# A change to a kernel

A Trainium2 kernel in raw Bass. Each change is traced through the code before it is run; then its result is given, and at the end why.

## The inputs

From the reference program:

~~~python
D_MODEL = 2048
BATCH = 1
SEQ = 256
DEPTH = 1
PLE_DIM = 256
A_HEADS = 16
A_KV_GROUPS = 4
A_REP = A_HEADS // A_KV_GROUPS
HEAD_DIM = 64
A_WIDTH = A_HEADS * HEAD_DIM
A_KV_WIDTH = A_KV_GROUPS * HEAD_DIM
CMP_LEN = 32
CMP_STRIDE = 16
CMP_RATIO = CMP_LEN // CMP_STRIDE
SEL_BLOCK = 64
SEL_TOP_N = 16
WINDOW = 512
Q_BLOCK = 128
FORCE_BONUS = 1000.0
B_WIDTH = D_MODEL // 2
B_GROUPS = 8
B_GROUP_DIM = B_WIDTH // B_GROUPS
B_CHUNK = 128
N_BRANCHES = 2
NEG = -1e30
EPS = 1e-6
IN_SPLITS = [A_WIDTH,
             6 * A_KV_WIDTH,
             3 * A_HEADS,
             A_WIDTH,
             2 * B_WIDTH,
             B_WIDTH,
             N_BRANCHES * D_MODEL]
IN_WIDTH = int(sum(IN_SPLITS))
SPLIT_IDX = [int(c) for c in np.cumsum(IN_SPLITS)[:-1]]
POOL_WIDTH = D_MODEL // 2
POOL_WINDOWS = (2, 4, 8, 16)
POOL_GROUP = POOL_WIDTH // len(POOL_WINDOWS)
LRU_WIDTH = D_MODEL // 2
LRU_HEADS = 8
LRU_HEAD_DIM = LRU_WIDTH // LRU_HEADS
CONV_WIDTH = 4
LRU_C = 8.0
def setup_inputs(seed=0):
    out = dict(first_inputs(seed))
    for name, value in second_inputs(seed + 1).items():
        if name != "x":
            out[name + "_2"] = value
    return out
def setup_inputs(seed=0):
    import zlib
    import numpy as np
    out = dict(_drawn_inputs(seed))
    spreads = {}
    factors = {'cmp_pe_k': 8.0,
     'cmp_w1_k': 2.703,
     'cmp_w2_k': 2.749,
     'cmp_pe_v': 3.517,
     'ln_v_g': 4.116,
     'ln_v_b': 25.263,
     'sgu_b': 3.284,
     'norm1_g_2': 2.744,
     'pool_b_2': 13.698,
     'pool_scale_2': 9.995,
     'gate_a_b_2': 64.0,
     'gate_x_b_2': 53.425,
     'norm_f_g_2': 21.89,
     'conv_b_2': 6.515,
     'norm2_g_2': 24.775}
    for name, (base, spread) in spreads.items():
        noise = np.random.default_rng([zlib.crc32(name.encode()), seed]).standard_normal(out[name].shape)
        drawn = base * np.exp(spread * noise) if base else spread * noise
        out[name] = __import__('jax').numpy.asarray(drawn.astype(out[name].dtype))
    for name, factor in factors.items():
        out[name] = (out[name] * factor).astype(out[name].dtype)
    return out
~~~

## The kernel

This version passes the check below. Parts that the changes do not touch are left out, as marked.

~~~python
from contextlib import ExitStack
import numpy as np
import concourse.bass as bass
from concourse import mybir
P = 128
TOK = 256
HALVES = TOK // P
D = 2048
KT = D // P
HEADS, GROUPS, HD = 16, 4, 64
REP = HEADS // GROUPS
A_WIDTH = HEADS * HD
B_WIDTH = D // 2
BT = B_WIDTH // P
CMP_LEN, CMP_STRIDE = 32, 16
# ... lines 16 to 23 left out
PEER_HEADS, KEYS, TOPK = 8, 128, 16
# ... lines 25 to 37 left out
PANEL = 2 * P
UNITS = 4
UNIT_KT = KT // 2
QUARTERS = 4
QUARTER_KT = KT // QUARTERS
# ... lines 43 to 46 left out
def section_starts():
    start, at = 0, {}
    for name, (panels, _) in SECTIONS.items():
        at[name] = start
        start += panels
    return at, start
STARTS, PANELS = section_starts()
STAGES = {name: n for n, name in enumerate(("h", "branches", "merged", "x1", "z2", "y", "z3"))}
# ... lines 55 to 65 left out
def vec_columns():
    at, col = {}, 0
    for name, rows in VEC_A + VEC_B:
        at[name] = (col, rows)
        col += rows
    return at, col
VEC_AT, VEC_COLS = vec_columns()
VEC_B_ROWS = VEC_COLS - P
ONCE = (
    "x_in", "x_in1", "vec_in", "sgu_in", "cmp_in", "pnat_in", "xnat_in", "wple_in", "blk2_in", "keys_in", "bc2_in", "bcf_in",
    "out_done",
    "ident_ready", "ones_ready", "dist_ready", "half_ready", "zero_ready", "pad_zeroed", "wt_ready",
    "small_t", "vecs_ready", "xss_ready", "xn_ready", "xt_done",
    "xh_ready", "x_ready", "sum_ready", "ss_done", "rt_ready",
    "kv_evac", "gl_ready", "gates_ready", "vall_ready", "keys_doubled",
    "kab_ready", "hid_done", "hid_tanh", "hid_ready", "kc_done", "kc_ready", "kcdup_done", "kcpad_ready",
    "vsum_ready", "xc_ready", "vsq_ready", "vrt_ready", "vg_ready", "y_ready", "sv_done",
    "sgu_t", "sgu_t_evac", "ob_ready", "pt_ready", "xt2_done", "xt2_ready",
# ... lines 84 to 90 stand in the diff
    "pt_done", "pts_ready", "pv_done", "o_free", "up_done", "x1_ready", "tg_looped", "pg_done", "x2_ready", "h2_ready", "sq_step",
    "top_ready", "ex_done", "idx_ready", "inner_ready", "gel_done", "w_ready",
    "u_used", "v_used", "v_added", "diag_ready", "dve_step", "act_step", "pool_step", "uz_step", "soft_step", "top_step", "gel_step",
)
AHEAD = 4
VALUES = (3, 5)
V_SLOTS, V_LEAD = 8, 4
U_SLOTS, U_AHEAD = 8, 6
SCORED = 4
def build(nc, T, out):
    f32, f32r, u32 = mybir.dt.float32, mybir.dt.float32r, mybir.dt.uint32
    ACT, ALU, AX = mybir.ActivationFunctionType, mybir.AluOpType, mybir.AxisListType
    ctx = ExitStack()
    with ctx:
        def sb(name, shape, dt=f32):
            return ctx.enter_context(nc.sbuf_tensor(name, shape, dt))
        S = {n: ctx.enter_context(nc.semaphore(n)) for n in ONCE + LOOPED}
# ... lines 108 to 118 left out
        RK = sb("RK", [P, 6144])
        RZ = sb("RZ", [P, 12352])
        RG = sb("RG", [P, 4096])
        SM = sb("SM", [P, 4424])
        def view(region, at, *dims):
            n = int(np.prod(dims))
            v = region[:, at:at + n]
# ... lines 126 to 130 left out
        xnat0 = view(RZ, 0, HALVES, D)
        xsq = [view(RG, 2048, D), view(RK, 0, D)]
# ... lines 133 to 153 left out
        xnat1 = view(RK, 2048, HALVES, D)
# ... lines 155 to 157 left out
        wple = view(RZ, 8256, 2, D)
# ... lines 159 to 177 left out
        g2bc = view(RG, 2048, D)
        qp = view(RZ, 8256, KT, TOK)
        znat = view(RZ, 4160, HALVES, D)
        ROWS = HALVES * PEER_HEADS
        scores = view(RK, 0, ROWS, 2, KEYS)
        row = view(RK, 4608, 2, KEYS)
        row2 = view(RK, 4864, 2, KEYS)
        cand = view(RK, 5120, TOPK, TOPK)
        cand2 = view(RK, 5376, TOPK, TOPK)
        diag = view(RK, 5632, 4, P)
        qlow, qhigh = (view(RZ, 8256 + D * n, D) for n in range(2))
        def raw_unit(j, u):
            return raw[:, 2 * ((STARTS["wq"] + j) % 2) + u].rearrange("p k n -> p (k n)")
        EARLY = [SM[:, 0:D], SM[:, D:2 * D], znat[:, 1, :], qhigh, SM[:, 0:D], SM[:, D:2 * D], znat[:, 1, :], qlow,
                 raw_unit(6, 0), SM[:, 0:D], raw_unit(6, 1), SM[:, D:2 * D], znat[:, 1, :], raw_unit(7, 0), qlow, raw_unit(7, 1)]
        EARLY_DOTS = {4: 1, 5: 2, 6: 3, 7: 4, 9: 5, 11: 6, 12: 7, 14: 8}
# ... lines 194 to 204 stand in the diff
            if k < 8:
                return vbuf[k], v_landed[k], (ROWS - 1) * 32 + 16
            if k < 12:
                return ubuf[k - 8], u_landed[k - 8], ROWS * 32 + 16
            return vbuf[k - 12], v_landed[k - 12], (ROWS - 1) * 32 + 32
        stage = view(RZ, 0, HALVES, D)
        ident = sb("ident", [P, P])
        identh = sb("identh", [P, P])
        vecA = view(RZ, 11264, P)
        vecB = RZ[0:VEC_B_ROWS, 11392:11392 + P]
        glT = RZ[0:3 * HEADS, 11520:11520 + TOK]
        w2bd = view(RZ, 11776, 2, P)
        dup = view(RZ, 12032, 2, P)
        ones = sb("ones", [P, P])
        half = sb("half", [P, 2])
        eps = sb("eps", [P, 2])
        dist = view(SM, 0, 800)
        cmask = view(SM, 800, 32)
        slopes = view(SM, 832, HEADS)
        slcur = view(SM, 848, REP)
        gates = view(SM, 852, HEADS, 6)
        lruC = gates[:].rearrange("p h s -> p (h s)")[:, 0:8 * BT]
        gcur = view(SM, 948, REP, 6)
        vecs = view(SM, 972, VEC_COLS)
        hid = view(SM, 1196, 2, 2 * NC_BLOCKS)
        kcT = view(SM, 1256, 2, NCP)
        kcpad = view(SM, 1288, 2, GROUPS, NCP)
        qcur = view(SM, 1416, 2, TOK)
        vcur = view(SM, 1928, 5, HD)
        rs1 = view(SM, 1928, TOK)
        th = view(SM, 2888, 2, PANEL * 2)
        hidt, hidn = (th[:, n, 0:2 * P].rearrange("p (s e) -> p s e", s=2) for n in range(2))
        def span_rows(s):
            return slice(32 * s, 32 * s + SPANS)
        gin = view(SM, 3912, PANEL * 2)
# ... lines 240 to 248 left out
        ti_u = sb("ti_u", [P, 2, TOPK], u32)
        ti_f = sb("ti_f", [P, 2, TOPK])
        top = sb("top", [P, 2, TOPK])
        pos = sb("pos", [P, TOPK], u32)
        posab = sb("posab", [P, 2, TOPK], u32)
        posf = sb("posf", [P, 2, TOPK])
        pick = sb("pick", [P, 2, TOPK])
        expf = sb("expf", [P, TOPK])
        idxu = sb("idxu", [P, 2, TOPK], u32)
        idxv = sb("idxv", [P, 2, TOPK], u32)
        nm = sb("nm", [P, 2])
        eg = sb("eg", [P, 2, TOPK])
        es = sb("es", [P, 2])
        er = sb("er", [P, 2])
        act = sb("act", [P, 2, TOPK])
        asq = sb("asq", [P, TOPK])
        ain = sb("ain", [P, 2, TOPK])
# ... lines 266 to 271 stand in the diff
        ssq = sb("ssq", [P, 4])
        PS = ctx.enter_context(nc.psum_tensor("PS", [P, 4096], f32))
        def bank(b, n=1):
            return PS[:, 512 * b:512 * (b + n)]
        def tiles2(b):
            return bank(b).rearrange("p (t n) -> p t n", t=2)
        firsts = bank(2)[:, 2 * P:], bank(2)[:, 0:2 * P]
        seconds = bank(3), bank(7)
        cmps = bank(6)[:, TOK:TOK + 4 * NCP].rearrange("p (s n) -> p s n", s=2)
        pT_ = bank(4, 2)
        pO = bank(6)[:, 0:TOK]
        def vec(name, n=None):
            c, rows = VEC_AT[name]
            return vecs[:, c:c + rows] if n is None else vecs[:, c + n:c + n + 1]
        def dview(a):
            return a.rearrange("(k p) n -> p k n", p=P)
        x_v = T["x"][0].rearrange("(h p) d -> p h d", p=P)
# ... lines 289 to 306 left out
            def do(self, ins):
                self.n += 1
                ins.then_inc(self.sem, 1)
                self.eng.wait_ge(self.sem, self.n)
        def load_vectors(eng, buf, group):
            r = 0
            for name, rows in group:
                src = vec_rows(name)
                if name.startswith("cmp_pe"):
                    for s in range(2):
                        eng.dma_start(buf[r:r + rows, s * HD:(s + 1) * HD], src).then_inc(S["vec_in"], 16)
                else:
                    eng.dma_start(buf[r:r + rows, :], src).then_inc(S["vec_in"], 16)
                r += rows
        @block.sync
        def _(sp):
            def load(section, j, i, first, second):
                n = STARTS[section] + j
                for u, src in enumerate((first, second)):
# ... lines 326 to 334 left out
            for section, col in (("q", COL_Q), ("gl", COL_GL), ("kv", COL_KV)):
                for j in range(SECTIONS[section][0]):
                    load_rows(section, j, 0, w_in, slice(col + j * PANEL, col + (j + 1) * PANEL))
            with sp.Fori(0, GROUPS) as i:
                for j, (col, step) in enumerate(((COL_U, 1), (COL_ZB, 1), (COL_V, 1), (COL_MERGE, 2), (COL_MERGE + PANEL, 2), (COL_ZA, 1))):
                    load_rows("main", j, i, w_in, bass.ds(i * (step * PANEL) + col, PANEL))
            for j in range(8):
# ... lines 342 to 348 left out
                load_rows("merge", j, 0, w_in, slice(col, col + PANEL))
# ... lines 350 to 369 left out
            for n, col in enumerate((B_WIDTH, 0, 2 * B_WIDTH)):
                for j in range(4):
                    load_rows("in2", 4 * n + j, 0, w_in2, slice(col + j * PANEL, col + (j + 1) * PANEL))
# ... lines 373 to 377 left out
            for s, name in enumerate(("peer_keys1_2", "peer_keys2_2")):
                sp.dma_start(keysn[:, s], T[name][0].rearrange("h k d -> k h d")).then_inc(S["keys_in"], 16)
            sp.dma_start(g2bc, T["norm2_g_2"][0].partition_broadcast(P)).then_inc(S["bc2_in"], 16)
            for j in range(8):
                load_rows("wq", j, 0, w_q, slice(j * PANEL, (j + 1) * PANEL))
            sp.wait_ge(S["znat_ready"], 2)
            sp.dma_start(gfbc, T["norm_f_g_2"].partition_broadcast(P)).then_inc(S["bcf_in"], 16)
            out_v = out[0].rearrange("(h p) d -> p h d", p=P)
            _, landed, count = last_slot(TOPK - 1)
            sp.wait_ge(S["fin_out"], 1)
            sp.wait_ge(landed, count)
            sp.dma_start(out_v[:, 0, :], stage[:, 0, :]).then_inc(S["out_done"], 16)
            for n in range(2):
                left, right = (slice(at, at + QUART) for at in (n * QUART, D // 2 + n * QUART))
                sp.wait_ge(S["fin_left"], n + 1)
                sp.dma_start(out_v[:, 1, left], stage[:, 1, left]).then_inc(S["out_done"], 16)
                sp.wait_ge(S["fin_out"], n + 2)
                sp.dma_start(out_v[:, 1, right], stage[:, 1, right]).then_inc(S["out_done"], 16)
            sp.wait_ge(S["out_done"], 80)
        @block.gpsimd
        def _(g):
# ... lines 399 to 420 left out
            for at, reps, n, step, base in parts:
                v = dist[:, at:at + reps * n].rearrange("p (a n) -> p a n", a=reps)
# ... lines 423 to 427 left out
            for s, base in enumerate((CMP_LEN - 1, CMP_LEN - 1 - P)):
# ... lines 429 to 442 left out
            for s, kind in enumerate("kv"):
                for hf in range(2):
                    rows = slice(HD * hf, HD * (hf + 1))
                    g.dma_start(w1bd[rows, s, :, rows], T[f"cmp_w1_{kind}"][0].rearrange("l d e -> d l e")).then_inc(S["cmp_in"], 16)
                    g.dma_start(w2bd[rows, s, rows], T[f"cmp_w2_{kind}"][0]).then_inc(S["cmp_in"], 16)
            for typ, which in enumerate((2, 4)):
# ... lines 449 to 484 left out
            for n, w in enumerate(WINDOWS):
# ... lines 486 to 506 left out
            def gather(table, buf, landed, idx, par, k):
                g.nop(nofuse=True)
                g.indirect_dma_start(buf, None, table, bass.IndirectOffsetOnAxis(ap=idx[:, par, k:k + 1], axis=0)).then_inc(landed, 16)
# ... lines 510 to 515 left out
            def gather_v(r, par, k, reused=True):
                if k == 0:
                    g.wait_ge(S["idx_ready"], r * 2 + 2)
                if reused:
                    g.wait_ge(S["v_used"], r * TOPK + (k + 1 - V_SLOTS))
# ... lines 521 to 546 left out
                        gather_v(r + 1, 1 - par, k - 8)
                    if k < TOPK - U_AHEAD:
                        gather_u(r + 1, 1 - par, U_AHEAD + k)
                    else:
                        gather_u(r + 2, par, k + U_AHEAD - TOPK)
            gather_row(0, 0)
            gather_row(1, 1)
            with g.Fori(1, ROWS // 2 - 1) as i:
                for par in range(2):
                    gather_row(i * 2 + par, par)
            for k in range(TOPK):
                if k < 8:
                    gather_v(ROWS - 2, 0, 8 + k)
                else:
                    gather_v(ROWS - 1, 1, k - 8)
                if k < TOPK - U_AHEAD:
                    gather_u(ROWS - 1, 1, U_AHEAD + k)
# ... lines 564 to 573 stand in the diff
        def _(a):
            line = Line(a, S["act_step"])
            load_vectors(a, vecA, VEC_A)
            def split_next(section, j, i=0, ahead=1, quarters=range(QUARTERS)):
                n, before = STARTS[section] + j + ahead, quarters_before(section, j + ahead, i)
                for q in quarters:
                    slot = 2 * (n % 2) + q // 2
                    a.wait_ge(w_landed[slot], unit_landed(section, j + ahead, i))
                    if n >= 1:
                        a.wait_ge(S["w_used"], before + (q + 1 - QUARTERS))
                    at = QUARTER_KT * (q % 2)
                    a.activation(WH[:, q], raw[:, slot, at:at + QUARTER_KT, :], ACT.Copy).then_inc(S["wh_ready"], 1)
            def split_x(c, src, gain=None):
                x = src[:, 4 * c:4 * c + 4, :]
                if gain is None:
                    ins = a.activation(XH[:, 4 * c:4 * c + 4, :], x, ACT.Copy)
                else:
                    for k in range(4):
                        ins = a.activation(XH[:, 4 * c + k, :], x[:, k, :], ACT.Copy, scale=gain(4 * c + k))
# ... lines 593 to 607 left out
            line.do(a.activation(xsq[0], xnat0[:, 0, :], ACT.Square, accum_out=ssn[:, 0:1]))
            a.activation(rtn[:, 0:1], ssn[:, 0:1], ACT.Sqrt, scale=1.0 / D, bias=eps[:, 0:1]).then_inc(S["rtn_ready"], 1)
            a.wait_ge(S["x_in1"], 16)
            a.activation(xsq[0][:, 0:D // 2], xnat0[:, 1, 0:D // 2], ACT.Square, accum_out=sums[:, 0:1]).then_inc(S["xss_ready"], 1)
            a.wait_ge(S["xss_ready"], 2)
            a.activation(rtn[:, 1:2], ssn[:, 1:2], ACT.Sqrt, scale=1.0 / D, bias=eps[:, 0:1]).then_inc(S["rtn_ready"], 1)
            a.wait_ge(S["vecs_ready"], 1)
            for c in range(4):
                split_next("q", 0, 0, ahead=0, quarters=(c,))
                a.wait_ge(S["xt_done"], c + 1)
                for k in range(4):
                    ins = a.activation(XH[:, 4 * c + k, :], bank(2 + 2 * (c % 3), 2)[:, k * TOK:(k + 1) * TOK], ACT.Copy, scale=vec("norm_g", 4 * c + k))
                ins.then_inc(S["xh_ready"], 1)
            for j in range(4):
# ... lines 622 to 624 left out
                a.activation(qT[:, 2 * j:2 * j + 2, :], tiles2(b), ACT.Copy, scale=HD ** -0.5).then_inc(bank_free[b], 1)
# ... lines 626 to 628 left out
            line.do(a.activation(glT, bank(b)[0:3 * HEADS, 0:TOK], ACT.Tanh, scale=0.5))
            a.sem_inc(bank_free[b], 1)
            a.sem_inc(S["gl_ready"], 1)
            for j in range(6):
# ... lines 633 to 643 left out
                if j == 3:
                    for s in range(2):
                        a.wait_ge(S["hid_done"], s + 1)
                        a.activation(hidt[span_rows(s), s, :], bank(2 + s)[span_rows(s), 0:P], ACT.Tanh, scale=0.5).then_inc(S["hid_tanh"], 1)
            with a.Fori(0, GROUPS) as i:
                for j in range(6):
# ... lines 650 to 652 left out
                    if j in (1, 5):
                        a.activation(th[:, b, :], bank(b), ACT.Tanh, scale=0.5).then_inc(S["th_ready"], 1)
                    elif j in (0, 2):
                        a.activation(th[:, b, :], bank(b), ACT.Square).then_inc(S["th_ready"], 1)
                        a.wait_ge(S["gin_ready"], i * 2 + (j // 2 + 1))
                        a.activation(th[:, b, :], gin[:], ACT.Tanh, scale=GELU_S * GELU_C).then_inc(S["th_ready"], 1)
                    else:
                        a.activation(merge[:, bass.ds(i * 4 + 2 * (j - 3), 2), :], tiles2(b), ACT.Tanh, scale=0.5)\
# ... lines 661 to 671 left out
                    if j < 4:
                        a.wait_ge(S["t_ready"], i * 4 + (j + 1))
                        segments = ((AT_SECOND, TOK), (AT_SECOND + TOK, TOK), (AT_FIRST, P), (AT_FIRST + P, P), (AT_CMP, NCP), (AT_CMP + NCP, NCP))
                        for n, (at, size) in enumerate(segments):
                            src = sT[:, at - AT_FIRST:at - AT_FIRST + size] if n < 4 else cmpT[:, j % 2, at:at + size]
                            ins = a.activation(eT[:, at:at + size], src, ACT.Exp, bias=nmx[:, n:n + 1],
                                               accum_out=sums[:, n:n + 1])
                        ins.then_inc(S["exp_done"], 1)
            def merge_gate(j):
                a.activation(merge[:, 16 + 2 * j:18 + 2 * j, :], tiles2(bank_of("merge", j)), ACT.Tanh, scale=0.5)\
                    .then_inc(bank_free[bank_of("merge", j)], 1)
            for j in range(7):
# ... lines 684 to 686 left out
                if j == 0:
                    b = bank_of("main", 2)
                    a.wait_ge(bank_free[b], evacuated("main", 2, GROUPS - 1) + 1)
                    for h in range(HALVES):
                        a.activation(vscr, vtok[:, h, :], ACT.Copy, accum_out=ssn[:, h:h + 1]).then_inc(S["vsum_ready"], 1)
                        a.wait_ge(S["vsum_ready"], h + 1)
                if j == 1:
                    for h in range(HALVES):
                        a.wait_ge(S["xc_ready"], h + 1)
                        a.activation(vscr, vtok[:, h, :], ACT.Square, accum_out=ssq[:, h:h + 1]).then_inc(S["vsq_ready"], 1)
                        a.wait_ge(S["vsq_ready"], h + 1)
                    a.activation(rtn[:], ssq[:, 0:HALVES], ACT.Sqrt, scale=1.0 / B_WIDTH, bias=eps[:, 1:2]).then_inc(S["vrt_ready"], 1)
# ... lines 699 to 730 left out
            a.activation(lruC[:, 8:16], lruC[:, 0:8], ACT.Exp, scale=-1.0).then_inc(S["lam_u"], 1)
# ... lines 732 to 737 left out
            def ple_gate(j, i):
                b = bank_of("ple", j)
                a.activation(th[:, b, :], bank(b), ACT.Tanh, scale=0.5).then_inc(S["tg_looped"], 1)
# ... lines 741 to 752 left out
            def gates(heads):
                for h in heads:
                    a.wait_ge(S["gate_mm"], h + 1)
                    a.activation(trT[:, h, :], bank(2 + h % 4)[:, 0:TOK], ACT.Tanh, scale=0.5, bias=lruC[:, 40 + h:41 + h]).then_inc(S["gate_evac"], 1)
                    a.activation(tiT[:, h, :], bank(2 + h % 4)[:, TOK:2 * TOK], ACT.Tanh, scale=0.5, bias=lruC[:, 48 + h:49 + h])\
                        .then_inc(S["gate_evac"], 1)
            def rates(heads):
                for h in heads:
                    a.activation(aT[:, h, :], trT[:, h, :], ACT.Exp, scale=lruC[:, 24 + h:25 + h], bias=lruC[:, 24 + h:25 + h])
                    a.activation(multT[:, h, :], trT[:, h, :], ACT.Tanh, scale=lruC[:, 32 + h:33 + h], bias=lruC[:, 32 + h:33 + h])\
                        .then_inc(S["rates_ready"], 1)
            def pool_outputs():
                for n in range(4):
                    a.wait_ge(S["pool_mm"], n + 1)
                    for t in range(2):
                        k = 2 * n + t
                        ins = a.activation(upad[:, k, PAD:PAD + TOK], tiles2(2 + n)[:, t, :], ACT.Identity, scale=vec("pool_scale_2", k),
# ... lines 770 to 774 left out
            for j in range(12):
# ... lines 776 to 783 left out
                elif j == 10:
# ... lines 785 to 787 left out
                elif j < 11:
# ... lines 789 to 795 left out
                if j == 0:
                    a.wait_ge(S["ss_done"], 1)
                    a.activation(rt[:], bank(7)[:, 0:TOK], ACT.Sqrt, scale=1.0 / D, bias=eps[:, 0:1]).then_inc(S["rt_ready"], 1)
                    a.wait_ge(S["ss2_ready"], 1)
                    a.activation(rt[:], gin[:, 0:TOK], ACT.Sqrt, scale=1.0 / D, bias=eps[:, 0:1]).then_inc(S["rt_ready"], 1)
# ... lines 801 to 805 left out
                if j >= 8:
# ... lines 807 to 809 left out
                    a.activation(t, gT[j - 8], ACT.Square).then_inc(S["th_ready"], 1)
                    a.wait_ge(S["gin_ready"], 2 * GROUPS + j - 7)
                    a.activation(th[:, b, :], gin[:], ACT.Tanh, scale=GELU_S * GELU_C).then_inc(S["th_ready"], 1)
# ... lines 813 to 829 left out
            def token_norm(hf):
                a.wait_ge(S["h2t_done"], hf + 1)
                a.activation(znat[:, hf, :], bank(4 * (1 - hf), 4), ACT.Square, accum_out=ssn[:, hf:hf + 1]).then_inc(S["ssn_ready"], 1)
                a.wait_ge(S["ssn_ready"], hf + 1)
                a.activation(rtn[:, hf:hf + 1], ssn[:, hf:hf + 1], ACT.Sqrt, scale=1.0 / D, bias=eps[:, 0:1]).then_inc(S["rtn_ready"], 1)
            def key_scores(h):
                a.wait_ge(S["sc_done"], h + 1)
                a.activation(scores[:, 0:ROWS].rearrange("p (f h) s k -> p f h (s k)", f=HALVES)[:, :, h, :], tiles2(2 + h % 2),
                             ACT.Copy).then_inc(S["sc_evac"], 1)
            for j in range(8):
# ... lines 840 to 845 left out
                if j == 0:
                    a.wait_ge(S["ss_done"], 2)
                    a.activation(rt[:], bank(3)[:, 0:TOK], ACT.Sqrt, scale=1.0 / D, bias=eps[:, 0:1]).then_inc(S["rt_ready"], 1)
                    token_norm(0)
            for h in range(SCORED, PEER_HEADS):
                key_scores(h)
            def expo(par, count):
                a.wait_ge(S["top_ready"], count)
                a.activation(eg[:, par, :], top[:, par, :], ACT.Exp, bias=nm[:, par:par + 1],
                             accum_out=es[:, par:par + 1]).then_inc(S["ex_done"], 1)
            expo(0, 1)
            def first_half_norm():
                a.wait_ge(S["v_used"], PEER_HEADS * TOPK)
                a.activation(stage[:, 0, :], bank(4, 4), ACT.Square, accum_out=ssn[:, 0:1]).then_inc(S["ssn_ready"], 1)
                a.wait_ge(S["ssn_ready"], 3)
                a.activation(rtn[:, 0:1], ssn[:, 0:1], ACT.Sqrt, scale=1.0 / D, bias=eps[:, 0:1]).then_inc(S["rtn_ready"], 1)
            def weight_row(r, par, first=False, last=False):
                if not first and not last:
                    expo(1 - par, r + 2)
# ... lines 865 to 871 stand in the diff
                        a.wait_ge(S["v_used"], r * TOPK + (n - 3))
                    a.activation(diag[:, n % 4, :], identh[:], ACT.Copy, scale=wk[:, par, k:k + 1]).then_inc(S["diag_ready"], 1)
            weight_row(0, 0, first=True)
            expo(1, 2)
            token_norm(1)
            weight_row(1, 1)
            with a.Fori(1, ROWS // 2 - 1) as i:
                for par in range(2):
# ... lines 880 to 892 stand in the diff
        @block.vector
        def _(v):
            line = Line(v, S["dve_step"])
            do = line.do
            def split_next(section, j, i=0, ahead=1, quarters=range(QUARTERS)):
                n, before = STARTS[section] + j + ahead, quarters_before(section, j + ahead, i)
                for q in quarters:
                    slot, at = 2 * (n % 2) + q // 2, QUARTER_KT * (q % 2)
                    v.wait_ge(S["wh_ready"], before + (q + 1))
                    v.tensor_tensor(WL[:, q], raw[:, slot, at:at + QUARTER_KT, :], WH[:, q].bitcast(f32), ALU.subtract).then_inc(S["wl_ready"], 1)
            def split_x(name, c, x, gain=None):
                v.wait_ge(S["xh_ready"], 4 * STAGES[name] + c + 1)
                if gain is None:
                    ins = v.tensor_tensor(XL[:, 4 * c:4 * c + 4, :], x, XH[:, 4 * c:4 * c + 4, :].bitcast(f32), ALU.subtract)
                else:
                    for k in range(4):
# ... lines 909 to 922 left out
            do(v.reciprocal(rsn[:, 0:1], rtn[:, 0:1]))
            v.tensor_scalar(xnat0[:, 0, :], xnat0[:, 0, :], rsn[:, 0:1], None, ALU.mult).then_inc(S["xn_ready"], 1)
            v.wait_ge(S["x_in1"], 16)
            right = xnat0[:, 1, D // 2:D]
            do(v.tensor_tensor_reduce(out=xsq[1][:, 0:D // 2], in0=right, in1=right, scale=1.0, scalar=0.0, op0=ALU.mult, op1=ALU.add,
                                      accum_out=sums[:, 1:2]))
# ... lines 929 to 931 left out
            do(v.reciprocal(rsn[:, 1:2], rtn[:, 1:2]))
            for n in range(2):
                x = xnat0[:, 1, n * D // 2:(n + 1) * D // 2]
                v.tensor_scalar(x, x, rsn[:, 1:2], None, ALU.mult).then_inc(S["xn_ready"], 1)
# ... lines 936 to 946 left out
            for j in range(6):
                split_next("kv", j, quarters=(0, 1) if j == 5 else range(QUARTERS))
                if j == 1:
                    v.wait_ge(S["small_t"], 2)
                    for seg, (branch, tile) in enumerate(((1, 1), (2, 1), (1, 0), (2, 0), (0, 0), (0, 1))):
# ... lines 952 to 992 left out
            with v.Fori(0, GROUPS) as i:
# ... lines 994 to 1001 left out
                for j in range(6):
# ... lines 1003 to 1014 left out
                    elif j in (1, 5):
# ... lines 1016 to 1025 left out
                    if j < 4:
# ... lines 1027 to 1038 left out
                        for n, at in ((0, sT[:, 2 * P:768]), (2, sT[:, 0:2 * P]), (4, cmpT[:, h % 2])):
                            ins = v.tensor_reduce(nmx[:, n:n + 2], at.rearrange("p (a n) -> p a n", a=2), AX.X, ALU.max, negate=True)
# ... lines 1041 to 1047 left out
                        for n, at, size in ((0, AT_SECOND, TOK), (2, AT_FIRST, P), (4, AT_CMP, NCP)):
                            e = eT[:, at:at + 2 * size].rearrange("p (a n) -> p a n", a=2)
                            ins = v.tensor_tensor(e, e, fac[:, n:n + 2].unsqueeze(2).to_broadcast([P, 2, size]), ALU.mult)
                        ins.then_inc(S["e_ready"], 1)
            for j in range(7):
# ... lines 1053 to 1058 left out
                if j == 2:
                    v.wait_ge(S["vrt_ready"], 1)
                    do(v.reciprocal(rsn[:], rtn[:]))
                    v.wait_ge(S["xc_ready"], HALVES)
                    v.wait_ge(S["sgu_in"], 64)
                    for h in range(HALVES):
                        v.scalar_tensor_tensor(vtok[:, h, :], vtok[:, h, :], rsn[:, h:h + 1], vgbc, op0=ALU.mult, op1=ALU.mult)\
# ... lines 1066 to 1176 left out
            for n, w in enumerate(WINDOWS):
# ... lines 1178 to 1227 left out
            def gated(n):
                pair = slice(2 * n, 2 * n + 2)
# ... lines 1230 to 1275 left out
            def token_norm(hf):
                v.wait_ge(S["rtn_ready"], 2 + hf + 1)
                do(v.reciprocal(rsn[:, hf:hf + 1], rtn[:, hf:hf + 1]))
                v.wait_ge(S["bc2_in"], 16)
                v.scalar_tensor_tensor(znat[:, hf, :], bank(4 * (1 - hf), 4), rsn[:, hf:hf + 1], g2bc, op0=ALU.mult, op1=ALU.mult)\
                    .then_inc(S["znat_ready"], 1)
            CHOOSE = 28
            def choose(r, par, before, piece):
# ... lines 1284 to 1289 left out
                def best8(values, best, at):
                    step(v.max(best[:, 0:8], values))
                    step(v.max_index(at[:, 0:8], best[:, 0:8], values))
                def next8(values, spare, best, at):
                    step(v.match_replace(spare, best[:, 0:8], values, LOWEST))
                    step(v.max(best[:, 8:16], spare))
                    step(v.max_index(at[:, 8:16], best[:, 8:16], spare))
# ... lines 1297 to 1335 left out
            def dot(hf, r, par, k, buf):
                v.wait_ge(u_landed[k % U_SLOTS], r * 32 + 16 * (k // U_SLOTS + 1))
                v.tensor_tensor_reduce(out=buf, in0=buf, in1=znat[:, hf, :], scale=1.0, scalar=0.0,
                                       op0=ALU.mult, op1=ALU.add, accum_out=act[:, par, k:k + 1]).then_inc(S["u_used"], 1)
            def weights(r, par):
# ... lines 1341 to 1352 left out
                v.scalar_tensor_tensor(wk[:, par, :], ath[:, par, :], 1.0, agx[:, par, :], op0=ALU.add, op1=ALU.mult)\
# ... lines 1354 to 1359 left out
            for j in range(8):
                for q in range(QUARTERS + 1):
# ... lines 1362 to 1374 left out
                    if (j, q) == (1, 2):
                        v.wait_ge(S["sc_evac"], 1)
# ... lines 1377 to 1382 left out
                    if (j, q) == (3, 1):
                        v.wait_ge(S["sc_evac"], 2)
# ... lines 1385 to 1393 left out
            v.wait_ge(S["sc_evac"], PEER_HEADS)
            def expert_row(hf, r, par, second=False, last=False):
                for k in range(TOPK):
                    if k == V_LEAD:
                        if not second:
                            v.wait_ge(S["v_used"], r * TOPK - TOPK)
                        v.tensor_copy(idxv[:, par, :], idxu[:, par, :]).then_inc(S["idx_ready"], 1)
                        v.wait_ge(S["idx_ready"], r * 2 + 2)
                    if k <= 10 and not last:
                        choose(r + 1, 1 - par, r * CHOOSE + CHOOSE, k)
                    if k == 11 and not last:
                        v.tensor_copy(idxu[:, 1 - par, :], expf[:]).then_inc(S["idx_ready"], 1)
                        v.wait_ge(S["idx_ready"], r * 2 + 3)
                    dot(hf, r, par, k, ubuf[k % U_SLOTS])
                weights(r, par)
            expert_row(0, 1, 1, second=True)
            token_norm(1)
            v.wait_ge(S["znat_ready"], 2)
            for r in range(2, ROWS - 1):
# ... lines 1413 to 1445 stand in the diff
            pe.sem_inc(S["s_free"], 1)
            pe.sem_inc(S["o_free"], 1)
            pe.sem_inc(S["pv_done"], AHEAD)
            def product(section, j, i=0, operand=None, tiles=2, outs=None, middle=None, second=None, third=None, by_tokens=False):
                b = bank_of(section, j)
                if STARTS[section] + j >= 2:
                    pe.wait_ge(bank_free[b], evacuated(section, j, i))
                before = quarters_before(section, j, i)
                for q in range(QUARTERS):
                    if q == 1 and second is not None:
                        second()
                    if q == 2 and middle is not None:
                        middle()
                    if q == 3 and third is not None:
                        third()
                    pe.wait_ge(S["wl_ready"], before + (q + 1))
                    o = tiles2(b if outs is None else outs[q // 2])
                    first = q == 0 or (outs is not None and q == 2)
                    last = q == QUARTERS - 1 or (outs is not None and q == 1)
                    def parts(pairs, begins, ends):
                        for k in range(QUARTER_KT):
                            n = QUARTER_KT * q + k
                            for t in range(tiles):
                                c = slice(t * P, (t + 1) * P)
                                for m, (w, x) in enumerate(pairs):
                                    left, right = (x[:, n, c], w[:, q, k, :]) if by_tokens else (w[:, q, k, c], x[:, n, :])
                                    ins = mm(o[:, t, :], left, right, start=(begins and k == t == m == 0),
                                             stop=(ends and k == QUARTER_KT - 1 and m == len(pairs) - 1), skip_group_check=True)
                        return ins
                    if operand is None:
                        ins = parts(((WH, XH), (WH, XL), (WL, XH)), first, last)
                    else:
# ... lines 1478 to 1480 left out
                        ins = parts(((WH, XL),), False, last)
                    ins.then_inc(S["w_used"], 1)
            def mean_square(n, halves):
                pe.wait_ge(S["sum_ready"], n + 1)
                for m in range(halves):
                    for t in range(2):
                        ins = mm(bank(3 if n else 7)[:, m * TOK:(m + 1) * TOK], ones[:], acc[:, m, t, :], start=(t == 0), stop=(t == 1), skip_group_check=True)
# ... lines 1488 to 1510 left out
            def compressed():
                pe.wait_ge(S["hid_ready"], 3)
                mm(bank(4)[:, 0:2 * NC_BLOCKS], w2bd[:, 0, :], hid[:, 0, :], start=True, stop=True).then_inc(S["kc_done"], 1)
                for t in range(2):
                    ins = mm(bank(5)[0:NC_BLOCKS, t * P:(t + 1) * P], hid[:, 1, t * NC_BLOCKS:(t + 1) * NC_BLOCKS], w2bd[:, 1, :], start=True, stop=True)
                ins.then_inc(S["kc_done"], 1)
            for j in range(6):
# ... lines 1518 to 1523 left out
                if j == 3:
                    pe.wait_ge(S["cmp_in"], 16 * 8)
                    pe.wait_ge(S["kab_ready"], 4)
                    for l in range(CMP_LEN):
                        part, at = l // CMP_STRIDE, l % CMP_STRIDE
                        for s in range(2):
                            blocks = kab[:, 2 * s + part].rearrange("p t (n l) -> p (t n) l", l=CMP_STRIDE)[:, part:part + SPANS, at]
                            ins = mm(bank(2 + s)[span_rows(s), 0:P], blocks, w1bd[:, s, l, :], start=(l == 0), stop=(l == CMP_LEN - 1))
# ... lines 1532 to 1540 left out
            for t in range(2):
                for s in range(2):
                    g = 2 * t + s
                    ins = mm(bank(6)[:, g * NCP:(g + 1) * NCP], dup[:, s, :], kcT[:, t, :], start=True, stop=True)
            ins.then_inc(S["kcdup_done"], 1)
            with pe.Fori(0, GROUPS) as i:
                def pair_scores(pr):
# ... lines 1548 to 1554 left out
                    first, second = (slice(0, P), P), (slice(P, TOK), TOK)
                    for par, outs, (queries, size) in ((0, firsts, first), (1, seconds, second), (0, seconds, second), (1, firsts, first)):
                        rows = slice(HD * par, HD * (par + 1))
                        if par == 1 and outs is firsts:
                            pe.wait_ge(S["first_done"], i * 2 + (pr + 1))
                        ins = mm(outs[par].rearrange("p (t n) -> p t n", t=2), qcur[rows, pr, queries], kcur[rows, :, 0:size], start=True, stop=True)
                        if par == 0 and outs is firsts:
                            ins.then_inc(S["first_done"], 1)
                    for hf in range(HALVES):
                        ins = mm(cmps[:, :, hf * NCP:(hf + 1) * NCP], qcur[:, pr, hf * P:(hf + 1) * P], kcpad[:, :, bass.ds(i, 1), :].rearrange("p s g n -> p (s g) n"),
                                 start=True, stop=True)
                    ins.then_inc(S["s_done"], 1)
                def head_turn(h):
                    pe.wait_ge(S["e_ready"], i * 4 + (h + 1))
                    tiles = (AT_FIRST, AT_SECOND, AT_FIRST + P, AT_SECOND + TOK, AT_SECOND + P, AT_SECOND + TOK + P)
                    for n, src in enumerate(tiles):
# ... lines 1571 to 1573 left out
                def pair_values(pr):
# ... lines 1575 to 1577 left out
                    for n, (at, size, src) in enumerate(((0, TOK, 0), (P, P, 512), (0, TOK, TOK), (P, P, 640), (0, TOK, 768))):
                        for par in range(2):
                            ins = mm(pO[HD * par:HD * (par + 1), at:at + size], vcur[:, n, :], pts[par][:, src:src + size],
                                     start=(n == 0), stop=(n == 4), skip_group_check=True)
# ... lines 1582 to 1590 left out
            def spatial(step):
# ... lines 1592 to 1597 left out
                if step == 6:
                    pe.wait_ge(S["wt_ready"], 1)
                    pe.wait_ge(S["y_ready"], HALVES)
                    for n in range(4):
                        for t in range(2):
                            g = 2 * n + t
                            for c in range(HALVES):
                                o = tiles2(4 + n)[:, t, c * P:(c + 1) * P]
                                ins = mm(o, vtok[:, c, g * P:(g + 1) * P], sguT[:, g, :], start=True, stop=True)
# ... lines 1607 to 1638 left out
            for j in range(8):
# ... lines 1640 to 1643 left out
                for t in range(2):
                    for k in range(2):
                        at = j * PANEL + t * P
                        ins = mm(tiles2(2 + b)[:, t, :], wple[:, k, at:at + P], pT[:, k, :], start=(k == 0), stop=(k == 1))
                ins.then_inc(S["pg_done"], 1)
            for j in range(12):
# ... lines 1650 to 1652 left out
                if j == 6:
                    pe.wait_ge(S["blk2_in"], 48)
                    for h in range(BT):
# ... lines 1656 to 1658 left out
                        mm(bank(2 + h % 4)[:, 0:TOK], gaw[:, h, :], xcT[:, h, :], start=True, stop=True)
                        mm(bank(2 + h % 4)[:, TOK:2 * TOK], gxw[:, h, :], xcT[:, h, :], start=True, stop=True).then_inc(S["gate_mm"], 1)
                if j == 9:
                    pe.wait_ge(S["gate_evac"], 2 * BT)
                    for n in range(4):
                        pe.wait_ge(S["pooled"], n + 1)
                        for t in range(2):
                            for k in range(2):
                                ins = mm(tiles2(2 + n)[:, t, :], poolw[:, n, k, t * P:(t + 1) * P], upad[:, 2 * n + k, PAD:PAD + TOK], start=(k == 0), stop=(k == 1))
# ... lines 1668 to 1676 left out
            def token_order(hf):
                b = 4 * (1 - hf)
                for k in range(KT):
                    ins = mm(bank(b + k // 4)[:, (k % 4) * P:(k % 4 + 1) * P], h2T[:, k, hf * P:(hf + 1) * P], ident[:],
                             start=(k % 4 == 0), stop=True, skip_group_check=True)
                return ins
            def key_scores(h):
# ... lines 1684 to 1686 left out
                if h >= 2:
                    pe.wait_ge(S["sc_evac"], h - 1)
                for hf in range(HALVES):
                    for s in range(2):
                        ins = mm(tiles2(2 + h % 2)[:, hf, s * KEYS:(s + 1) * KEYS], qp[:, 2 * h + s, hf * P:(hf + 1) * P], keysT[:, s, h, :],
                                 start=True, stop=True, skip_group_check=True)
# ... lines 1693 to 1702 left out
                key_scores(h)
            pe.wait_ge(S["sc_evac"], PEER_HEADS)
            token_order(1).then_inc(S["h2t_done"], 1)
            pe.wait_ge(S["znat_ready"], 1)
            def combine(hf, left, right):
                for c in range(4):
                    ins = mm(bank(4 * (1 - hf) + c), left, right[:, 512 * c:512 * (c + 1)], start=False, stop=True, skip_group_check=True)
                return ins
            def value_row(hf, r):
                for k in range(TOPK):
                    s = k % V_SLOTS
                    pe.wait_ge(S["diag_ready"], r * TOPK + (k + 1))
                    pe.wait_ge(v_landed[s], r * 32 + 16 * (k // V_SLOTS + 1))
                    combine(hf, diag[:, k % 4, :], vbuf[s]).then_inc(S["v_used"], 1)
            for hf in range(HALVES):
                with pe.Fori(0, PEER_HEADS // 2 - hf) as i:
# ... lines 1719 to 1734 stand in the diff
        "gate_x_b_2", "lru_lambda_2", "w_out_2", "norm2_g_2", "peer_wq_2", "peer_keys1_2", "peer_keys2_2", "peer_u_2",
        "peer_v_2", "norm_f_g_2"]
def kernel(**inputs):
    import concourse.bacc as bacc
    from concourse.bass_utils import run_bass_kernel_spmd
    nc = bacc.Bacc("TRN2", target_bir_lowering=False, num_devices=1)
    arrays, aps = {}, {}
    for name in _INS:
        a = np.ascontiguousarray(inputs[name])
        arrays[f"in_{name}"] = a
        aps[name] = nc.dram_tensor(f"in_{name}", a.shape, mybir.dt.from_np(a.dtype), kind="ExternalInput").ap()
    out = nc.dram_tensor("out", (1, TOK, D), mybir.dt.float32, kind="ExternalOutput").ap()
    build(nc, aps, out)
    result = run_bass_kernel_spmd(nc, [arrays], core_ids=[0])
    return result.results[0]["out"]
~~~

## The check

Each version is built for the chip and then run in the instruction-level simulator with its race detector on. The run must end, and the outputs must be finite and agree with the reference within bounds. A version can fail by a data race, a semaphore race, a deadlock, NaN or inf, wrong values, a read of memory that it has not written, or a refusal by the build. The simulator fills memory that was never written with NaN and refuses most reads of bytes that still belong to an earlier tile.

## Change 1, to the kernel above

~~~diff
--- before.py
+++ after.py
@@ -84,7 +84,7 @@
     "ss2_ready", "rs1_ready", "res_ready", "gx_ready", "pooled", "pool_mm", "pool_y", "xc2_ready", "lam_u", "lam_ready",
     "lam_abs", "inv_ready", "gate_mm", "gate_evac", "rates_ready", "mult2_ready", "mult_ready", "lru_y",
     "keys_t", "keys_evac", "h2t_done", "ssn_ready", "rtn_ready", "znat_ready", "sc_done",
-    "sc_evac", "fin_y", "fin_sum", "fin_rs", "fin_out", "fin_left",
+    "sc_evac", "fin_y", "fin_sum", "fin_sq", "fin_rs", "fin_out", "fin_left",
 )
 LOOPED = (
     "wh_ready", "wl_ready", "w_used", "qv_ready", "first_done", "th_ready", "gin_ready", "oa_ready", "s_done", "s_free", "t_ready", "exp_done", "e_ready",
@@ -194,11 +194,9 @@
         EARLY_UNITS = {8: (6, 0), 10: (6, 1), 13: (7, 0), 15: (7, 1)}
         RAW_DOTS = (9, 11, 14, 16)
         gfbc = g2bc
-        vacc, whole, gained = SM[:, 0:D], qlow, qhigh[:, 0:D // 2]
+        vacc, gained = SM[:, 0:D // 2], qhigh[:, 0:D // 2]
         QUART = D // 4
         squares_out = SM[:, D:2 * D]
-        LAST_PE = (0, 2, 4, 6, 8, 10, 12, 13, 15)
-        LAST_DVE = (1, 3, 5, 7, 9, 11, 14)
         ubuf = [view(RAW, (s + 2) % 4 * D, D) for s in range(4)] + [view(RZ, D * n, D) for n in range(2)] + [qlow, qhigh]
         vbuf = [view(EX, s * D, D) for s in (0, 2, 4, 6, 1, 3, 5, 7)]
         def last_slot(k):
@@ -266,6 +264,7 @@
         ath = sb("ath", [P, 2, TOPK])
         agx = sb("agx", [P, 2, TOPK])
         wk = sb("wk", [P, 2, TOPK])
+        wkh = sb("wkh", [P, TOPK])
         ssn = sb("ssn", [P, 2])
         rtn = sb("rtn", [P, 2])
         rsn = sb("rsn", [P, 2])
@@ -564,10 +563,9 @@
             for k in range(8, TOPK):
                 if k < 12:
                     g.wait_ge(S["u_used"], (ROWS - 1) * TOPK + (k + 1))
-                elif k - 12 in LAST_DVE:
-                    g.wait_ge(S["v_added"], (k - 12) // 2 + 1)
                 else:
-                    g.wait_ge(S["v_used"], (ROWS - 1) * TOPK + (k - 12) // 2 + 1)
+                    g.wait_ge(S["v_added"], k - 12 + 1)
+                    g.wait_ge(S["v_used"], (ROWS - 1) * TOPK + (k - 12) + 1)
                 buf, landed, _ = last_slot(k)
                 gather(peer_v, buf, landed, idxv, 1, k)
         @block.scalar
@@ -865,7 +863,7 @@
                 a.wait_ge(S["inner_ready"], r + 1)
                 a.activation(ath[:, par, :], ain[:, par, :], ACT.Tanh, scale=GELU_S * GELU_C).then_inc(S["gel_done"], 1)
                 a.wait_ge(S["w_ready"], r + 1)
-                for n, k in enumerate(LAST_PE if last else range(TOPK)):
+                for n, k in enumerate(range(TOPK)):
                     if last and n == 4:
                         first_half_norm()
                     if n >= 4 or not first:
@@ -880,13 +878,14 @@
                     weight_row(i * 2 + par, par)
             weight_row(ROWS - 2, 0)
             weight_row(ROWS - 1, 1, last=True)
-            for c in range(4):
-                at = slice(c * QUART, (c + 1) * QUART)
-                a.wait_ge(S["fin_y"], c + 1)
-                a.activation(squares_out[:, at], whole[:, at], ACT.Square, accum_out=ssq[:, c:c + 1]).then_inc(S["ssn_ready"], 1)
+            for c in range(2):
+                a.wait_ge(S["v_used"], (ROWS - 1) * TOPK + TOPK + c)
+                a.activation(squares_out[:, c * QUART:(c + 1) * QUART], bank(c), ACT.Square, accum_out=ssq[:, c:c + 1]).then_inc(S["ssn_ready"], 1)
+            a.activation(squares_out[:, 3 * QUART:], vacc[:, QUART:], ACT.Square, accum_out=ssq[:, 3:4]).then_inc(S["ssn_ready"], 1)
             a.wait_ge(S["fin_sum"], 1)
             a.activation(rtn[:, 1:2], ssn[:, 1:2], ACT.Sqrt, scale=1.0 / D, bias=eps[:, 0:1]).then_inc(S["rtn_ready"], 1)
             a.wait_ge(S["fin_rs"], 1)
+            a.wait_ge(S["fin_y"], 2)
             for n in range(2):
                 at = slice(n * QUART, (n + 1) * QUART)
                 a.activation(stage[:, 1, at], gained[:, at], ACT.Copy, scale=rsn[:, 1:2]).then_inc(S["fin_left"], 1)
@@ -1413,33 +1412,34 @@
                 expert_row(r // PEER_HEADS, r, r % 2)
             expert_row(1, ROWS - 1, 1, last=True)
             v.wait_ge(S["w_ready"], ROWS)
-            for n, k in enumerate(LAST_DVE):
-                if n == 4:
+            do(v.tensor_scalar(wkh[:], wk[:, 1, :], 0.5, None, ALU.mult))
+            v.wait_ge(S["v_used"], (ROWS - 1) * TOPK)
+            for k in range(TOPK):
+                if k == 5:
                     v.wait_ge(S["rtn_ready"], 5)
                     do(v.reciprocal(rsn[:, 0:1], rtn[:, 0:1]))
                     v.wait_ge(S["bcf_in"], 16)
                     v.scalar_tensor_tensor(stage[:, 0, :], bank(4, 4), rsn[:, 0:1], gfbc, op0=ALU.mult, op1=ALU.mult).then_inc(S["fin_out"], 1)
                 buf, landed, count = last_slot(k)
                 v.wait_ge(landed, count)
-                if n == 0:
-                    v.tensor_scalar(vacc, buf, wk[:, 1, k:k + 1], None, ALU.mult).then_inc(S["v_added"], 1)
-                else:
-                    v.scalar_tensor_tensor(vacc, buf, wk[:, 1, k:k + 1], vacc, op0=ALU.mult, op1=ALU.add).then_inc(S["v_added"], 1)
-                v.wait_ge(S["v_added"], n + 1)
-            for c in range(4):
+                v.scalar_tensor_tensor(vacc, buf[:, D // 2:], wkh[:, k:k + 1], bank(2, 2) if k == 0 else vacc, op0=ALU.mult, op1=ALU.add)\
+                    .then_inc(S["v_added"], 1)
+                v.wait_ge(S["v_added"], k + 1)
+            v.tensor_tensor_reduce(out=squares_out[:, 2 * QUART:3 * QUART], in0=vacc[:, 0:QUART], in1=vacc[:, 0:QUART], scale=1.0, scalar=0.0,
+                                   op0=ALU.mult, op1=ALU.add, accum_out=ssq[:, 2:3]).then_inc(S["fin_sq"], 1)
+            for c in range(2):
                 at = slice(c * QUART, (c + 1) * QUART)
-                v.wait_ge(S["v_used"], (ROWS - 1) * TOPK + len(LAST_PE) + c)
-                v.scalar_tensor_tensor(whole[:, at], vacc[:, at], 0.5, bank(c), op0=ALU.mult, op1=ALU.add).then_inc(S["fin_y"], 1)
-            v.wait_ge(S["fin_y"], 4)
-            do(v.tensor_tensor(gained, whole[:, 0:D // 2], gfbc[:, 0:D // 2], ALU.mult))
-            v.wait_ge(S["ssn_ready"], 7)
+                v.wait_ge(S["v_used"], (ROWS - 1) * TOPK + TOPK + c)
+                v.tensor_tensor(gained[:, at], bank(c), gfbc[:, at], ALU.mult).then_inc(S["fin_y"], 1)
+            v.wait_ge(S["fin_sq"], 1)
+            v.wait_ge(S["ssn_ready"], 6)
             v.tensor_reduce(ssn[:, 1:2], ssq[:], AX.X, ALU.add).then_inc(S["fin_sum"], 1)
             v.wait_ge(S["rtn_ready"], 6)
             v.reciprocal(rsn[:, 1:2], rtn[:, 1:2]).then_inc(S["fin_rs"], 1)
             v.wait_ge(S["fin_rs"], 1)
             for n in range(2):
                 at = slice(D // 2 + n * QUART, D // 2 + (n + 1) * QUART)
-                v.scalar_tensor_tensor(stage[:, 1, at], whole[:, at], rsn[:, 1:2], gfbc[:, at], op0=ALU.mult, op1=ALU.mult).then_inc(S["fin_out"], 1)
+                v.scalar_tensor_tensor(stage[:, 1, at], vacc[:, n * QUART:(n + 1) * QUART], rsn[:, 1:2], gfbc[:, at], op0=ALU.mult, op1=ALU.mult).then_inc(S["fin_out"], 1)
         @block.tensor
         def _(pe):
             mm, tr = nc.tensor.matmul, nc.tensor.transpose
@@ -1719,16 +1719,14 @@
                     for par in range(2):
                         value_row(hf, i * 2 + (PEER_HEADS * hf + par))
             value_row(1, ROWS - 2)
-            for n, k in enumerate(LAST_PE):
+            for k in range(TOPK):
                 buf, landed, count = last_slot(k)
-                pe.wait_ge(S["diag_ready"], (ROWS - 1) * TOPK + n + 1)
+                pe.wait_ge(S["diag_ready"], (ROWS - 1) * TOPK + k + 1)
                 pe.wait_ge(landed, count)
-                if k < TOPK - 1:
-                    combine(1, diag[:, n % 4, :], buf).then_inc(S["v_used"], 1)
-                else:
-                    for c in range(4):
-                        mm(bank(c), diag[:, n % 4, :], buf[:, 512 * c:512 * (c + 1)], start=False, stop=True, skip_group_check=True)\
-                            .then_inc(S["v_used"], 1)
+                for c in range(2):
+                    ins = mm(bank(c), diag[:, k % 4, :], buf[:, 512 * c:512 * (c + 1)], start=False, stop=True, skip_group_check=True)
+                    if c or k == TOPK - 1:
+                        ins.then_inc(S["v_used"], 1)
 _INS = ["x", "p", "norm_g", "w_in", "cmp_pe_k", "cmp_w1_k", "cmp_w2_k", "cmp_pe_v", "cmp_w1_v", "cmp_w2_v", "ln_v_g",
         "ln_v_b", "sgu_w", "sgu_b", "w_up_a", "w_up_b", "w_out", "w_ple", "w_ple_gate", "final_g", "norm1_g_2", "w_in_2",
         "pool_w_2", "pool_b_2", "pool_scale_2", "conv_w_2", "conv_b_2", "gate_a_w_2", "gate_a_b_2", "gate_x_w_2",
~~~

### Trace

1. The diff, hunk by hunk.
   - ONCE gains the semaphore `fin_sq`.
   - `vacc` shrinks to `SM[:, 0:D // 2]`; `whole`, `LAST_PE` and `LAST_DVE` go.
   - `wkh` [P, 16] is allocated.
   - gpsimd: gathers k = 12..15 wait on both `v_added` and `v_used`.
   - ScalarE: the last row makes 16 diagonals; the closing squares read `bank(0)`, `bank(1)` and `vacc[:, QUART:]`; a wait on `fin_y` 2 is added.
   - VectorE: `wkh` is made; 16 accumulations run on the right half, seeded from `bank(2, 2)`; a square-reduce increments `fin_sq`; `gained` is read from banks 0 and 1; `stage` is filled from `vacc`.
   - TensorE: all 16 slots, banks 0 and 1 only.

2. `v_used` counts. ROWS = 16, so the last row starts at 240. The PE loop increments once per k on c = 1 for k = 0..14, reaching 255. At k = 15 both matmuls increment: 256, then 257. ScalarE waits for 240 + 16 + c, which is 256 for bank 0 and 257 for bank 1. VectorE uses the same values. `diag` has four slots: at n = 4 ScalarE waits for `v_used` 241, which is k = 0 done; at n = 15 it waits for 252, k = 11 done. The counts match.

3. Can the last row's slots be overwritten too early? `last_slot(12)` is `vbuf[0]`, last used by k = 0. gpsimd waits for `v_added` 1 and `v_used` 241, so both readers of `vbuf[0]` are done. For k = 15 it waits for `v_added` 4 and `v_used` 244, so both readers of `vbuf[3]` are done. Slots 8..11 are `ubuf[0..3]`, guarded by the retained `u_used` wait. Both consumers also wait on `landed` for each k. This closes.

4. Is there a wait cycle? VectorE needs `v_used` 240, which comes from `value_row(1, ROWS - 2)`, before the last row. Its k = 0 then releases gather 12, once PE has done k = 0. At k = 5 VectorE waits for `rtn_ready` 5, supplied by `first_half_norm()` at n = 4 on ScalarE. That norm needs only `v_used` 128 and its own square. ScalarE's diagonals depend on PE, which depends on slots k < 12 and on gathers released by k = 0..3. No cycle appears.

5. The seed. At k = 0 VectorE reads `bank(2, 2)` after `v_used` 240. The preceding `value_row` wrote banks 0..3 through `combine`, whose increment sits on the last matmul; matmuls complete in program order by the Trainium skill's TensorE page. PE then touches only banks 0 and 1, so banks 2 and 3 are stable and apart from the concurrent writes. The seed is a VectorE operand from PSUM with `buf` from SBUF: one PSUM tensor input, which is legal. The output is in SBUF.

6. The factor. The old final sum was `vacc * 0.5 + bank(c)`, with the diagonals made from `identh` and `wk`. Now `wkh = 0.5 * wk` multiplies each row directly and the bank seed has weight one. Algebraically this is the same sum. `wkh` is written under `do(...)`, which waits for completion, before k = 0 reads it.

7. Accumulations in VectorE. Each adds to `v_added` and the next line waits for `k + 1`; after k = 15 it has waited for 16. The square-reduce reads `vacc[:, 0:QUART]` afterwards, so its source is settled on that engine. It writes `squares_out` columns 1024..1535, while ScalarE writes 0..1023 and 1536..2047. These are disjoint, and `vacc` holds SM columns 0..1023, below `squares_out`, which starts at 2048.

8. Who orders ScalarE's third square? The line is `a.activation(squares_out[:, 3 * QUART:], vacc[:, QUART:], ACT.Square, ...)`. It reads SM columns 512..1023, the right part of `vacc`, which VectorE's `scalar_tensor_tensor` writes at every k. The waits in front of it are `v_used` 256 and 257. Both are raised by PE. Does PE reaching 257 imply `v_added` 16?
   - PE at k = 15 waits for `diag_ready` 256, which ScalarE itself raises, and for `landed` of slot 15.
   - Slot 15's gather waited for `v_added` 4 and `v_used` 244.
   - So the chain carries VectorE's progress to `v_added` 4 only.
   - ScalarE's own earlier waits, `w_ready` 16 and `v_used` values among them, do not cover the later additions.
   
   With `v_added` at 4, VectorE may still have twelve writes of `vacc` to make, k = 4..15. Nothing after those writes is waited for before the ScalarE read: `fin_sum`, `fin_rs` and `fin_y` come later in the queue. The removed code had `a.wait_ge(S["fin_y"], c + 1)` before each square, which ordered the read after VectorE's write of `whole`; this wait left with the hunk. The new `fin_y` wait stands after the squares. The suspicion is therefore confirmed: the read and the k = 15 write of the same SBUF bytes have no ordering edge.

9. The same pair in time. PE per k does two 512-column matmuls; VectorE per k does a 1024-column two-tensor fp32 operation at one element per cycle. Once slot 15 lands, PE can plausibly finish before VectorE, though ScalarE's two bank squares take some time. Whatever the schedule, the missing edge remains, and a detector that goes by ordering sees it.

10. Banks 0 and 1 at the end. ScalarE squares `bank(c)` after `v_used` 256 + c, and VectorE multiplies `bank(c)` by `gfbc` after the same value. Neither waits for the other. The Trainium skill's PSUM page says that two engines reading one bank and quadrant together also collide. The removed code had only VectorE read these banks. This is a second unordered pair, milder in that both sides are reads.

11. The remaining totals. `ssn_ready` stands at 3 after `first_half_norm`, and three closing squares bring it to 6, matching VectorE's wait. `ssq[:, 2:3]` comes from VectorE itself under `fin_sq` 1. `rtn_ready` reaches 6, `fin_y` 2, `fin_left` 2 and `fin_out` 3. `gained` is awaited through `fin_y` 2 before ScalarE copies from it. No count is unreachable.

12. Weighing. Counts, slot reuse, the seed and the factor hold. The missing order between VectorE's last `vacc` writes and ScalarE's square is present on every schedule, and the bank 0/1 read pair is in the same class. Wrong values could follow from stale `vacc`, but the race detector should report first. The forecast is a data race.

Verdict before the run: it fails with a data race (chance of passing: 4 in 100).

### Result

The version failed with a data race.

~~~text
PsumBankConflict: PSUM bank conflict (core 0): DVE READ(PS) and the earlier Activation READ(PS) both use PSUM bank 0, partitions 0-31, and nothing orders them: the earlier instruction is Activation instruction #1032 and engine DVE is only synchronized with Activation instructions through #1031.
Prior Instruction I-3714 : ACT Activation wait:S[v_used]>=256 out=[dt.float32@SM_set+2048:[[4424, 128], [1, 512]], dt.float32@ssq_set:[[4, 128], [1, 1]]] in=[dt.float32@PS_set:[[4096, 128], [1, 512]], 0, 1, 0] func=ActivationFunctionType.Square  update:S[ssn_ready]++1
Current Instruction I-7425 : DVE TensorTensor wait:S[v_used]>=256 out=[dt.float32@RZ_set+10304:[[12352, 128], [1, 512]]] in=[dt.float32@PS_set:[[4096, 128], [1, 512]], dt.float32@RG_set+2048:[[4096, 128], [1, 512]]] op=AluOpType.mult  update:S[fin_y]++1
~~~

## Trying a fix

Step 10 found it: DVE's `gained` multiply (I-7425) and Activation #1032, the square I-3714, both read bank 0 after `v_used` 256, unordered. DVE must wait for `ssn_ready` 4 + c. Step 8's separate `vacc` race needs ScalarE to wait for `v_added` 16.

~~~diff
--- before.py
+++ after.py
@@ -882,4 +882,5 @@
                 a.wait_ge(S["v_used"], (ROWS - 1) * TOPK + TOPK + c)
                 a.activation(squares_out[:, c * QUART:(c + 1) * QUART], bank(c), ACT.Square, accum_out=ssq[:, c:c + 1]).then_inc(S["ssn_ready"], 1)
+            a.wait_ge(S["v_added"], TOPK)
             a.activation(squares_out[:, 3 * QUART:], vacc[:, QUART:], ACT.Square, accum_out=ssq[:, 3:4]).then_inc(S["ssn_ready"], 1)
             a.wait_ge(S["fin_sum"], 1)
@@ -1431,4 +1432,5 @@
                 at = slice(c * QUART, (c + 1) * QUART)
                 v.wait_ge(S["v_used"], (ROWS - 1) * TOPK + TOPK + c)
+                v.wait_ge(S["ssn_ready"], 4 + c)
                 v.tensor_tensor(gained[:, at], bank(c), gfbc[:, at], ALU.mult).then_inc(S["fin_y"], 1)
             v.wait_ge(S["fin_sq"], 1)
~~~

`ssn_ready` is 3 before the closing squares, so 4 and 5 mark the ends of the reads of banks 0 and 1. `v_added` 16 follows the last write of `vacc`. The bank squares need only `v_used`, and VectorE raises `v_added` 16 before its new waits, so no cycle forms. No total changes. What remains is a second fault hidden by the first, perhaps around left-out lines or a reused region; that risk looks small. Chance of passing: 88 in 100.

The patched version passed the check.

The run confirms that the two waits together pass the check; neither was tried alone, and the patched version was not run on a chip. The patch cures the fault and keeps the whole change. The `v_used` wait kept on VectorE adds no order, since ScalarE's squares already wait for it. "DVE must wait" is too strict: ScalarE's square of each bank could wait for `fin_y` of VectorE's read instead, since only some order between the two reads is needed.

## Why change 1 failed

The rule comes from the message and from the Trainium skill's PSUM page: two engines may not access one bank and quadrant at once, reads included. A wait on TensorE's `v_used` orders each reader after the matmul, but not the readers with each other. Before the change the squares read `whole` in SBUF, and only VectorE read these banks at the end. By that page an overlap on a chip raises `PSUM_COLLISION` and gives mostly wrong data, so a chip can be harmed (not run).

The trace in hindsight. The forecast of a data race was right. Step 10 found the reported pair, but steps 8 and 12 put the `vacc` race first. Step 10 is false in "milder in that both sides are reads": the same page says that read against read raised the error on 20 of 20 executes and that colliding readers mostly get wrong data. Step 9 rests on a guess about speeds.

Step 8's race stands in the failing version, because the chain to `v_used` 257 carries only `v_added` 4, but the message does not name it. The patched version does not have it: `a.wait_ge(S["v_added"], TOPK)` waits for all 16 additions. The result confirms step 10's unordered pair for bank 0; no message showed the pair for bank 1 or step 8's race.

To carry over. When a change lets a second engine access a PSUM bank in a quadrant that another engine accesses, check that waits, direct or through a chain, order the two accesses, even if both are reads: a shared wait on the matmul's semaphore orders each reader after the write, not the two reads.
